# A change to a kernel

A Trainium2 kernel in Tile for eight cores. Each change is traced through the code before it is run; then its result is given, and at the end why.

## The inputs

From the reference program:

~~~python
D_MODEL = 1024
BATCH = 1
SEQ = 256
DEPTH = 2
GRID_W = 64
CTX_LEN = 256
N_HEADS = D_MODEL // 128
HEAD_DIM = 64
V_DIM = 2 * HEAD_DIM
QK_WIDTH = N_HEADS * 2 * HEAD_DIM
V_WIDTH = N_HEADS * V_DIM
F_GROUPS = 4
F_WIDTH = D_MODEL // 2
F_GROUP_DIM = F_WIDTH // F_GROUPS
IN_WIDTH = 2 * QK_WIDTH + V_WIDTH + F_WIDTH
Q_BLOCK = 128
ROPE_THETA = 10000.0
ROPE_AXIS_DIM = HEAD_DIM // 2
ROPE_HALF = ROPE_AXIS_DIM // 2
ATTN_SCALE = HEAD_DIM ** -0.5
N_EXPERTS = 16
N_GROUPS = 4
EXPERTS_PER_GROUP = N_EXPERTS // N_GROUPS
TOP_K = 2
D_EXPERT = D_MODEL // 2
EPS = 1e-6
kernel_name = "hybrid_diffattn_fourier_groupmoe_dit"
_drawn_inputs = setup_float32
def setup_float32(seed: int = 0) -> dict:
    key = jax.random.key(0)
    ks = jax.random.split(key, 24)
    f32 = jnp.float32
    L, D = DEPTH, D_MODEL
    nrm = lambda k, shape, s: jax.random.normal(k, shape, f32) * s
    return {
        "x": nrm(ks[0], (BATCH, SEQ, D), 1.0),
        "c": nrm(ks[1], (BATCH, D), 1.0),
        "ctx": nrm(ks[2], (BATCH, CTX_LEN, D), 1.0),
        "c_ctx": nrm(ks[3], (D,), 1.0),
        "w_ada": nrm(ks[4], (L, D, 6 * D), 0.5 * D ** -0.5),
        "b_ada": nrm(ks[5], (L, 6 * D), 0.02),
        "g_norm1": 1.0 + nrm(ks[6], (L, D), 0.02),
        "w_in": nrm(ks[7], (L, D, IN_WIDTH), D ** -0.5),
        "lam_qk": nrm(ks[8], (L, 4, HEAD_DIM), 0.1),
        "g_subln": 1.0 + nrm(ks[9], (L, V_DIM), 0.02),
        "w_attn_out": nrm(ks[10], (L, V_WIDTH, D), V_WIDTH ** -0.5),
        "w_four_out": nrm(ks[11], (L, F_WIDTH, D), F_WIDTH ** -0.5),
        "w_gate": nrm(ks[12], (L, D, 2 * D), D ** -0.5),
        "b_gate": nrm(ks[13], (L, 2 * D), 0.02),
        "w_out": nrm(ks[14], (L, D, D), D ** -0.5),
        "g_norm2": 1.0 + nrm(ks[15], (L, D), 0.02),
        "w_router": nrm(ks[16], (D, N_EXPERTS), D ** -0.5),
        "b_router": nrm(ks[17], (N_EXPERTS,), 0.01),
        "w_e_gate": nrm(ks[18], (L, N_EXPERTS, D, D_EXPERT), D ** -0.5),
        "w_e_up": nrm(ks[19], (L, N_EXPERTS, D, D_EXPERT), D ** -0.5),
        "w_e_down": nrm(ks[20], (L, N_EXPERTS, D_EXPERT, D), D_EXPERT ** -0.5),
        "g_final": 1.0 + nrm(ks[21], (D,), 0.02),
    }
def setup_float32(seed=0):
    import zlib
    import numpy as np
    out = dict(_drawn_inputs(seed))
    spreads = {}
    factors = {'g_norm1': 4.028, 'lam_qk': 3.019, 'g_subln': 3.098, 'b_gate': 4.179, 'g_final': 2.75}
    for name, (base, spread) in spreads.items():
        noise = np.random.default_rng([zlib.crc32(name.encode()), seed]).standard_normal(out[name].shape)
        drawn = base * np.exp(spread * noise) if base else spread * noise
        out[name] = __import__('jax').numpy.asarray(drawn.astype(out[name].dtype))
    for name, factor in factors.items():
        out[name] = (out[name] * factor).astype(out[name].dtype)
    return out
def setup_inputs():
    return {k: jnp.asarray(v).astype(jnp.bfloat16) for k, v in setup_float32(0).items()}
~~~

## The kernel

This version passes the check below. Parts that the changes do not touch are left out, as marked.

~~~python
import math
import numpy as np
import concourse.bass as bass
import concourse.tile as tile
from concourse import mybir
bf = mybir.dt.bfloat16
f32 = mybir.dt.float32
hp = mybir.dt.float16
ALU = mybir.AluOpType
ACT = mybir.ActivationFunctionType
AX = mybir.AxisListType
G = [list(range(8))]
R8 = ("core_a", "core_b", "hbm")
EPS = 1e-6
CAPS = (128, 80)
def input_shard_spec():
    return {
        "c": (None, R8),
        "x": (None, None, R8),
        "ctx": (None, None, R8),
        "g_norm1": (None, R8),
        "g_norm2": (None, R8),
# ... lines 23 to 33 left out
def host_tables():
# ... lines 35 to 37 left out
    C = np.zeros((128, 256), np.float32)
    S = np.zeros((128, 256), np.float32)
# ... lines 40 to 44 left out
        S[p] = np.sin(ang[:, ax, i]) * (-1.0 if half == 0 else 1.0)
# ... lines 46 to 49 left out
    CF, SF = np.cos(th) / math.sqrt(128), np.sin(th) / math.sqrt(128)
# ... lines 51 to 54 left out
    CL, SL = (np.cos(ph) / 16).astype(np.float32), (-np.sin(ph) / 16).astype(np.float32)
    L = np.stack([CL.reshape(2, 128, 256), SL.reshape(2, 128, 256)], 0).transpose(2, 1, 0, 3)
# ... lines 57 to 68 left out
def kernel(tc, ins, outs):
    nc = tc.nc
    import ml_dtypes
    C, S, perm, dft, L, tri, tie, iot, iotcol = host_tables()
# ... lines 73 to 83 left out
    with (
        tc.tile_pool(name="w", bufs=1) as W,
        tc.tile_pool(name="act", bufs=1) as A,
        tc.tile_pool(name="tmp", bufs=2) as T,
        tc.psum_pool(name="ps", bufs=1) as PS,
    ):
        def mm(shape, dt=f32):
            return PS.tile(shape, dt, name="mm", tag="mm", bufs=6)
        def tp(shape, dt=hp):
            return PS.tile(shape, dt, name="tp", tag="tp", bufs=2)
        def big(shape, nm, dt=hp):
            return A.tile(shape, dt, name=nm, tag="big", bufs=2)
        def t1(shape, nm, dt=hp):
            return T.tile(shape, dt, name=nm, tag="t1", bufs=4)
        def t2(shape, nm, dt=f32):
            return T.tile(shape, dt, name=nm, tag="t2", bufs=3)
        V, SC, GP, PE = nc.vector, nc.scalar, nc.gpsimd, nc.tensor
        cT = A.tile([128, 2], bf, name="cT")
        nc.sync.dma_start(out=cT[:, 0:1], in_=ins["c_ctx"].rearrange("(p o) -> p o", o=1))
        nc.sync.dma_start(out=cT[:, 1:2], in_=ins["c"].rearrange("o p -> p o"))
        xs = A.tile([128, 4, 128], bf, name="xs")
        ident = A.tile([128, 128], bf, name="ident")
        gn1 = A.tile([128, 2], bf, name="gn1")
        nc.scalar.dma_start(out=xs[:, 0:2, :], in_=ins["ctx"][0].rearrange("(t p) d -> p t d", p=128))
        nc.scalar.dma_start(out=xs[:, 2:4, :], in_=ins["x"][0].rearrange("(t p) d -> p t d", p=128))
        wada = [W.tile([128, 6144], bf, name="wada0", tag="wada")]
# ... lines 110 to 112 left out
        win = [W.tile([128, 8, 512], bf, name="win0", tag="win")]
        wgt = [W.tile([128, 8, 256], bf, name="wgt0", tag="wgt")]
        wao = [W.tile([128, 8, 128], bf, name=f"wao{l}") for l in range(2)]
        w4 = [W.tile([128, 8, 128], bf, name=f"w4{l}") for l in range(2)]
        wo = [W.tile([128, 8, 128], bf, name=f"wo{l}") for l in range(2)]
        weg = [W.tile([128, 2, 8, 512], bf, name=f"weg{l}", tag="weg", bufs=1) for l in range(1)]
        weu = [W.tile([128, 2, 8, 512], bf, name=f"weu{l}", tag="weu", bufs=1) for l in range(1)]
        wed = [W.tile([128, 2, 4, 1024], bf, name=f"wed{l}", tag="wed", bufs=1) for l in range(1)]
        def load_in(l, D, part=("qk", "vf")):
            src = ins["w_in"][l].rearrange("(k p) n -> p k n", p=128)
            if "qk" in part:
                for j in (1, 0):
                    D(win[l][:, :, j * 128:(j + 1) * 128], src[:, :, bass.ds(pid * 128 + j * 1024, 128)])
            if "vf" in part:
                D(win[l][:, :, 384:512], src[:, :, bass.ds((pid // 2) * 128 + 3072, 128)])
                D(win[l][:, :, 256:384], src[:, :, bass.ds(pid * 128 + 2048, 128)])
        def load_gate(l, D):
            src = ins["w_gate"][l].rearrange("(k p) n -> p k n", p=128)
            D(wgt[l][:, :, 0:128], src[:, :, own])
            D(wgt[l][:, :, 128:256], src[:, :, bass.ds(pid * 128 + 1024, 128)])
        def load_rest(l, D):
            D(wao[l][:], ins["w_attn_out"][l].rearrange("(k p) n -> p k n", p=128))
            s4 = ins["w_four_out"][l].rearrange("(k p) n -> p k n", p=64)
            D(w4[l][0:64], s4)
            D(w4[l][64:128], s4)
            D(wo[l][:], ins["w_out"][l].rearrange("(k p) n -> p k n", p=128))
        def load_down(l, D, e, n):
            c = slice(n * 512, (n + 1) * 512)
            D(wed[l][:, e, :, c], ins["w_e_down"][l, e].rearrange("(k p) n -> p k n", p=128)[:, :, c])
        def load_gate_up(l, D, e):
            D(weg[l][:, e], ins["w_e_gate"][l, e].rearrange("(k p) n -> p k n", p=128))
        def load_up(l, D, e):
            load_gate_up(l, D, e)
            D(weu[l][:, e], ins["w_e_up"][l, e].rearrange("(k p) n -> p k n", p=128))
        def load_down(l, D, e):
            D(wed[l][:, e], ins["w_e_down"][l, e].rearrange("(k p) n -> p k n", p=128))
        def hold(dma, trig):
            tc.add_manual_dep(dma.ins, trig.ins.name, mybir.DependencyInfo(mybir.DependencyClass.Sync, mybir.DependencyReason.DATA), reason="yields to what comes first")
            return dma
        probes = A.tile([1, 16], hp, name="probes")
        probed = []
        def arrived(ap):
            i = len(probed)
            probed.append(nc.sync.dma_start(out=probes[0:1, i:i + 1], in_=ap))
            trig = probed[-1]
            def load(out, src):
                d = nc.sync.dma_start(out=out, in_=src)
                tc.add_manual_dep(d.ins, trig.ins.name, mybir.DependencyInfo(mybir.DependencyClass.NoSync, mybir.DependencyReason.DATA), reason="queued behind")
            return load
        def behind(op, name):
            tc.add_manual_dep(op.ins, name, mybir.DependencyInfo(mybir.DependencyClass.NoSync, mybir.DependencyReason.DATA), reason="queued behind")
        def held(trig):
            return lambda out, src: hold(nc.sync.dma_start(out=out, in_=src), trig)
        k16 = A.tile([128, 128 + 1024 + 128 + 1152], hp, name="k16")
        k32 = A.tile([128, 512 + 16 + 9], f32, name="k32")
# ... lines 168 to 172 left out
        def weights1b(D):
            wgt.append(W.tile([128, 8, 256], bf, name="wgt1", tag="wgt"))
            load_gate(1, D)
            load_rest(1, D)
            weg.append(W.tile([128, 2, 8, 512], bf, name="weg1", tag="weg", bufs=1))
            weu.append(W.tile([128, 2, 8, 512], bf, name="weu1", tag="weu", bufs=1))
            wed.append(W.tile([128, 2, 4, 1024], bf, name="wed1", tag="wed", bufs=1))
            load_up(1, D, 0)
            load_down(1, D, 0)
        def small(name, shape, src, dt=bf):
            t = A.tile(shape, dt, name=name)
            nc.gpsimd.dma_start(out=t[:], in_=src)
            return t
        bgt = A.tile([128, 2, 2], bf, name="bgt")
        bada = A.tile([128, 2, 6], bf, name="bada")
# ... lines 188 to 198 left out
        wrf = A.tile([128, 16], f32, name="wrf")
        brf = A.tile([128, 16], f32, name="brf")
        nlam = A.tile([128, 2], f32, name="nlam")
        gs = A.tile([128, 2], f32, name="gs")
        bgh = A.tile([128, 2, 2], f32, name="bgh")
        g32 = A.tile([128, 1], f32, name="g32")
        def small_math(trig):
# ... lines 206 to 210 left out
            ls = A.tile([128, 4], f32, name="ls")
# ... lines 212 to 219 left out
        onesh = A.tile([128, 128], hp, name="onesh")
        V.memset(onesh[:], 1.0)
        vpid = nc.vector.partition_id()
        onesf = A.tile([128, 1], f32, name="onesf")
        V.memset(onesf[:], 1.0)
        identh = A.tile([128, 128], hp, name="identh")
        V.tensor_copy(identh[:], ident[:])
        mhalf = A.tile([128, 4], f32, name="mhalf")
        V.memset(mhalf[:], -0.5)
        shrz = A.tile([128, 8, 128], hp, name="shrz")
        GP.memset(shrz[:], 0.0)
        indz = A.tile([128, 2, 128], hp, name="indz")
        GP.memset(indz[:], 0.0)
        th = T.tile([128, 2], f32, name="th")
        SC.activation(th[:], cT[:], ACT.Tanh, scale=0.5)
        V.tensor_scalar(th[:], th[:], 0.5, 0.5, ALU.mult, ALU.add)
        sT = A.tile([128, 2], bf, name="sT")
        V.tensor_tensor(sT[:], th[:], cT[:], ALU.mult)
        def allgather(out_ap, in_ap, pattern, kind="repeat"):
            with tc.collective(replica_groups=G, shared_outs=[out_ap], sems=1) as cc:
                (recv,) = cc.sems
                inc = cc.remote_dma_broadcast_einops(out_ap, in_ap, remote_sem=recv, **{kind: pattern})
                sent = list(nc.all_instructions())[-1]
                cc.wait_inc(recv, inc, acquire=[out_ap])
            return sent
        def ada_send(l, chunks, tag):
            n = len(chunks)
            psr = mm([128, n * 16])
            for i, j in enumerate(chunks):
                for s in range(8):
                    c0 = i * 16 + s * 2
                    PE.matmul(psr[:, c0:c0 + 2], lhsT=wada[l][:, j * 1024 + s * 128:j * 1024 + (s + 1) * 128], rhs=sT[:], start=True, stop=True)
            snd = A.tile([128, 8, n, 2], f32, name="snd" + tag)
            done = V.tensor_copy(snd[:].rearrange("p s j t -> p j s t"), psr[:].rearrange("p (j s t) -> p j s t", j=n, s=8))
            if tag == "0":
                load_in(0, held(done), ("qk",))
            rcv = A.tile([128, 8, n * 2], f32, name="rcv" + tag)
            allgather(rcv[:], snd[:].rearrange("p s j t -> p s (j t)"), "R p S f -> S p R f", kind="rearrange")
            return l, chunks, tag, rcv
        def ada_recv(l, chunks, tag, rcv, after=None):
            n = len(chunks)
            m = A.tile([128, n, 2], f32, name="mada" + tag)
            red = V.tensor_reduce(m[:].rearrange("p j t -> p (j t)"), rcv[:].rearrange("p r f -> p f r"), AX.X, ALU.add)
            if after is not None:
                hold(red, after)
            V.tensor_tensor(m[:], m[:], bada[:, l, chunks[0]:chunks[0] + n].unsqueeze(2).broadcast_to([128, n, 2]), ALU.add)
            return {j: m[:, i] for i, j in enumerate(chunks)}
        def scale_of(sc, g, nm):
            a = A.tile([128, 2], f32, name=nm)
            V.tensor_scalar(a[:], sc, 1.0, g, ALU.add, ALU.mult)
            return a
        wvu = [A.tile([128, 8, 256], hp, name=f"wvu{l}", tag="wvu", bufs=1) for l in range(1)]
        def fold_turn(l, name):
            if l:
                wvu.append(A.tile([128, 8, 256], hp, name="wvu1", tag="wvu", bufs=1))
            SC.copy(wvu[l][:, :, 0:128], win[l][:, :, 256:384])
            wts = []
            for k in range(0, 8, 4):
                pt = tp([128, 4, 128], bf)
                for i in range(4):
                    t = PE.transpose(pt[:, i], win[l][:, k + i, 384:512], ident[:])
                    if name is not None:
                        behind(t, name)
                wt = t1([128, 4, 128], "wt", bf)
                SC.copy(wt[:], pt[:])
                wts.append(wt)
            return wts
        def fold_dft(l, wts, name):
            for k, wt in zip((0, 4), wts):
                pu = mm([128, 4, 128])
                for i in range(4):
                    d = PE.matmul(pu[:, i], lhsT=wt[:, i], rhs=dftc[:], start=True, stop=True)
                    if name is not None:
                        behind(d, name)
                V.tensor_copy(wvu[l][:, k:k + 4, 128:256], pu[:])
        xT = A.tile([128, 512], f32, name="xT")
        pt = tp([128, 512], bf)
        for t in range(4):
            PE.transpose(pt[:, t * 128:(t + 1) * 128], xs[:, t], ident[:])
        V.tensor_copy(xT[:], pt[:])
        def sumsq(xT_ap, n, dst):
            sq = t2([128, n], "sq")
            SC.activation(sq[:], xT_ap, ACT.Square)
            for t in range(n // 128):
                PE.matmul(dst(t), lhsT=sq[:, t * 128:(t + 1) * 128], rhs=onesf[:], start=True, stop=True)
        def rstd_of(ss, nt, nm, after=None):
            rc = A.tile([128, nt], f32, name="rc" + nm)
            V.tensor_scalar(rc[:], ss, 1.0 / 1024, EPS, ALU.mult, ALU.add)
            done = GP.tensor_tensor(rc[:], rc[:], mhalf[:, 0:nt], ALU.pow)
            if after is not None:
                behind(done, after.name)
            return rc
        def rstd_send(xT_ap, n, nm):
            nt = n // 128
            p1 = mm([128, nt])
            sumsq(xT_ap, n, lambda t: p1[:, t:t + 1])
            s1 = A.tile([128, nt], f32, name="s1" + nm, tag="s1")
            V.tensor_copy(s1[:], p1[:])
            s8 = A.tile([128, 8, nt], f32, name="s8" + nm, tag="s8")
            allgather(s8[:], s1[:], "R p f -> S p R f")
            return s8, nt, nm
        def rstd_recv(s8, nt, nm, after=None):
            ss = A.tile([128, nt], f32, name="ss" + nm)
            V.tensor_reduce(ss[:], s8[:].rearrange("p r f -> p f r"), AX.X, ALU.add)
            return rstd_of(ss[:], nt, nm, after)
        def rstd(xT_ap, n, nm):
            return rstd_recv(*rstd_send(xT_ap, n, nm))
        def rows(rc, nt, nm):
            rh = A.tile([128, nt], bf, name="rh" + nm, tag="rh")
            V.tensor_copy(rh[:], rc[:])
            rl = A.tile([128, nt], bf, name="rl" + nm, tag="rl")
            V.tensor_tensor(rl[:], rc[:], rh[:], ALU.subtract)
            rb = mm([128, nt * 128])
            for t in range(nt):
                for part in (rh, rl):
                    PE.matmul(rb[:, t * 128:(t + 1) * 128], lhsT=part[:, t:t + 1].broadcast_to([128, 128]), rhs=ident[:], start=part is rh, stop=part is rl)
            return rb
        def inverse(rc, nt, nm):
            ri = A.tile([128, nt], f32, name="ri" + nm)
            V.reciprocal(ri[:], rc[:])
            return ri
        def spread(rc, nm):
            rb = rows(rc, 4, nm)
            rs_ = A.tile([128, 512], f32, name="rbs" + nm, tag="rbs")
            SC.copy(rs_[:], rb[:])
            return rs_, inverse(rc, 4, nm)
        def norm1_first(a, sh, xr):
            h32 = t2([128, 512], "h32")
            hi = A.tile([128, 512], hp, name="hi0", tag="hhi")
# ... lines 349 to 357 left out
            lo = A.tile([128, 512], hp, name="lo0", tag="hlo")
# ... lines 359 to 363 left out
            D = arrived((hia[0:1, 0, 0:1]))
            D(k16[:], t_c16[:])
            D(k32[:], t_c32[:])
            D = arrived((loa[0:1, 0, 0:1]))
# ... lines 368 to 371 left out
        def shift_cols(sh, nm):
            sp4 = A.tile([128, 4], hp, name="sp4" + nm)
            V.tensor_copy(sp4[:, 0:2], sh)
            V.tensor_tensor(sp4[:, 2:4], sh, sp4[:, 0:2], ALU.subtract)
            out = A.tile([128, 8, 4], hp, name="shc" + nm)
            allgather(out[:], sp4[:], "R p f -> S p R f")
            return out
        def shift_rows(sh, nm):
            sh16 = A.tile([128, 2], hp, name="sh16" + nm)
            V.tensor_copy(sh16[:], sh)
            pt = tp([2, 128])
            PE.transpose(pt[:], sh16[:], identh[:])
            st = A.tile([2, 128], hp, name="str" + nm)
            V.tensor_copy(st[:], pt[:])
            allgather(shrz[0:2], st[:], "R p f -> S p R f")
        def scaled(xv, a, rbs, streams, nm):
            ua = t2([128, 256 * len(streams)], nm)
            for i, s in enumerate(streams):
                c = slice(i * 256, (i + 1) * 256)
                V.scalar_tensor_tensor(ua[:, c], xv[:, c], a[:, s:s + 1], rbs[:, s * 256:(s + 1) * 256], ALU.mult, ALU.mult)
            return ua
        def norm1_next(a, rbs, rinv):
            ua = scaled(xT[:], a, rbs, [0, 1], "ua")
            hi = A.tile([128, 512], hp, name="hi1", tag="hhi")
            SC.copy(hi[:], ua[:])
            lo = A.tile([128, 512], hp, name="lo1", tag="hlo")
            V.tensor_tensor(lo[:], ua[:], hi[:], ALU.subtract)
            hia = big([128, 8, 512], "hia")
            allgather(hia[:], hi[:], "R p f -> S p R f")
            rc = rstd(xT[:], 512, "n11")
            loa = big([128, 8, 512], "loa")
            allgather(loa[:], lo[:], "R p f -> S p R f")
            weights1b(arrived((loa[0:1, 0, 0:1])))
            return hia, loa, rc
        def layer(l, hT, loT, adas, rbs, rinv, rc1=None, shc=None):
            last = l == 1
            Tn = 256 if last else 512
            lo = 512 - Tn
            streams = [1] if last else [0, 1]
            if last:
                fold_dft(l, fold_turn(l, None), None)
            kp = mm([128, 512])
            for k in range(8):
                last_k = PE.matmul(kp[:], lhsT=win[l][:, k, 128:256], rhs=hT[:, k, :], start=k == 0, stop=False)
            if not last:
                wts = fold_turn(l, last_k.ins.name)
            qp = mm([128, Tn])
            for k in range(8):
                last_hi = PE.matmul(qp[:], lhsT=win[l][:, k, 0:128], rhs=hT[:, k, lo:512], start=k == 0, stop=False)
            if last:
                rho = A.tile([128, 4], f32, name="rho1")
                V.tensor_tensor(rho[:], rc1[:], rinv[:], ALU.mult)
            if not last:
                fold_dft(l, wts, last_hi.ins.name)
            vb = A.tile([128, 4, 256], hp, name=f"vb{l}", tag="vb")
            if last:
                wsp = mm([128, 2, 4])
                for j in range(2):
                    for k in range(8):
                        PE.matmul(wsp[:, j], lhsT=win[l][:, k, j * 128:(j + 1) * 128], rhs=shc[:, k], start=k == 0, stop=k == 7)
                ws4 = A.tile([128, 2, 4], f32, name="ws4")
                V.tensor_copy(ws4[:], wsp[:])
                wsh = A.tile([128, 2, 2], f32, name="wsh")
                V.tensor_tensor(wsh[:], ws4[:, :, 0:2], ws4[:, :, 2:4], ALU.add)
                shv = []
                for s in range(2):
                    n = 256 if s else 128
                    sv = mm([128, n])
                    for k in range(8):
                        PE.matmul(sv[:], lhsT=shc[:, k, s:s + 1].broadcast_to([128, 128]), rhs=wvu[l][:, k, 0:n], start=k == 0, stop=k == 7)
                    shv.append(A.tile([128, n], f32, name=f"shv{s}"))
                    SC.copy(shv[s][:], sv[:])
                rb = rows(rho, 4, "rho1")
                rhob = A.tile([128, 512], f32, name="rhob")
                SC.copy(rhob[:], rb[:])
            for t in range(4):
                n = 128 if (last and t < 2) else 256
                vp = mm([128, n])
                for k in range(8):
                    PE.matmul(vp[:], lhsT=hT[:, k, t * 128:(t + 1) * 128], rhs=wvu[l][:, k, 0:n], start=k == 0, stop=k == 7)
                if last:
                    V.scalar_tensor_tensor(vb[:, t, 0:n], vp[:], rho[:, t:t + 1], shv[t // 2][:, 0:n], ALU.mult, ALU.add)
                else:
                    (SC.copy if t % 2 else V.tensor_copy)(vb[:, t, 0:n], vp[:])
            for k in range(8):
                PE.matmul(kp[:], lhsT=win[l][:, k, 128:256], rhs=loT[:, k, :], start=False, stop=k == 7)
            for k in range(8):
                last_lo = PE.matmul(qp[:], lhsT=win[l][:, k, 0:128], rhs=loT[:, k, lo:512], start=False, stop=k == 7)
            gt = A.tile([128, 2, Tn], hp, name=f"gt{l}", tag="gt")
            def gates(js=(0, 1)):
                for j in js:
                    gp = mm([128, Tn])
                    for k in range(8):
                        PE.matmul(gp[:], lhsT=wgt[l][:, k, j * 128:(j + 1) * 128], rhs=hT[:, k, lo:512], start=k == 0, stop=k == 7)
                    if last:
                        gsp = mm([128, 2])
                        for k in range(8):
                            PE.matmul(gsp[:], lhsT=wgt[l][:, k, j * 128:(j + 1) * 128], rhs=shc[:, k, 1:4:2], start=k == 0, stop=k == 7)
                        gsb = A.tile([128, 2], f32, name=f"gsb{j}")
                        V.tensor_scalar(gsb[:], gsp[:], 0.5, None, ALU.mult)
                        V.tensor_tensor(gsb[:, 0:1], gsb[:, 0:1], gsb[:, 1:2], ALU.add)
                        V.tensor_tensor(gsb[:, 0:1], gsb[:, 0:1], bgh[:, l, j:j + 1], ALU.add)
                        gr_ = t2([128, Tn], "gr_")
                        V.tensor_tensor(gr_[:], gp[:], rhob[:, lo:512], ALU.mult)
                        SC.activation(gt[:, j], gr_[:], ACT.Tanh, bias=gsb[:, 0:1], scale=0.5)
                    else:
                        SC.activation(gt[:, j], gp[:], ACT.Tanh, bias=bgh[:, l, j:j + 1], scale=0.5)
            qk = {}
            for nm, ps_, o in (("k", kp, 0), ("q", qp, lo)):
                hi = A.tile([128, 512], hp, name=nm + "hi", tag=nm + "hi")
                low = A.tile([128, 512], hp, name=nm + "lo", tag=nm + "lo")
                n = 512 - o
                r2 = t1([128, 256], "r2", f32)
                if last:
                    sc_ = wsh[:, 0 if nm == "q" else 1]
                    kr = t2([128, 512], "kr")
                    V.tensor_tensor(kr[:, o:512], ps_[:], rhob[:, o:512], ALU.mult)
                    for i in range(o // 256, 2):
                        c = slice(i * 256, (i + 1) * 256)
                        SC.activation(hi[:, c], kr[:, c], ACT.Identity, bias=sc_[:, i:i + 1])
                        V.scalar_tensor_tensor(low[:, c], kr[:, c], sc_[:, i:i + 1], hi[:, c], ALU.add, ALU.subtract)
                    V.scalar_tensor_tensor(r2[:], kr[:, 256:512], sc_[:, 1:2], ropc, ALU.add, ALU.mult)
                else:
                    SC.copy(hi[:, o:512], ps_[:])
                    V.tensor_tensor(low[:, o:512], ps_[:], hi[:, o:512], ALU.subtract)
                    V.tensor_tensor(r2[:], ps_[:, n - 256:n], ropc, ALU.mult)
                rp = mm([128, 256])
                PE.matmul(rp[:], lhsT=permt, rhs=hi[:, 256:512], start=True, stop=False)
                PE.matmul(rp[:], lhsT=permt, rhs=low[:, 256:512], start=False, stop=True)
                r1 = t1([128, 256], "r1", f32)
# ... lines 502 to 506 left out
                if not last:
                    if nm == "k":
                        hold(V.tensor_scalar(bgh[:], bgt[:], 0.5, None, ALU.mult), last_lo)
                        ada_in = ada_send(0, [2, 3, 4, 5], "0b")
                        gates([0])
                    else:
                        gates([1])
                        small_math(turned)
            (khi, klo), (qhi, qlo) = qk["k"], qk["q"]
            oz = A.tile([128, Tn], hp, name=f"oz{l}", tag="oz")
            zp = mm([128, Tn // 2])
            for hf in range(2):
                s = 1 if last else hf
                for i in range(4):
                    tt, cs = i // 2, i % 2
                    c0 = hf * 128 if last else 0
                    w = 128 if last else 256
                    PE.matmul(zp[64 * hf:64 * hf + 64, :], lhsT=vb[:, 2 * s + tt, 128 + 64 * cs:192 + 64 * cs],
                              rhs=seq[:, tt, cs, c0:c0 + w], start=i == 0, stop=i == 3)
            zs = A.tile([128, Tn // 2], hp, name=f"zs{l}", tag="zs")
            SC.copy(zs[:], zp[:])
            za = A.tile([128, 8, Tn // 2], hp, name=f"za{l}", tag="za")
            allgather(za[:], zs[:], "R p f -> S p R f")
            if not last:
                wada.append(W.tile([128, 6144], bf, name="wada1", tag="wada"))
                arrived(za[0:1, 0, 0:1])(wada[1][:], ins["w_ada"][1])
            def scores(qt):
                nk = 512 if qt >= 2 else 256
                sm = T.tile([128, 2], f32, name="sm", bufs=4)
                p = T.tile([128, 2, 512], hp, name="p", tag="p", bufs=3)
                for m in range(2):
                    sp = mm([128, nk])
                    mr, qc = slice(64 * m, 64 * m + 64), slice(qt * 128, (qt + 1) * 128)
                    PE.matmul(sp[:], lhsT=qhi[mr, qc], rhs=khi[mr, 0:nk], start=True, stop=False)
                    PE.matmul(sp[:], lhsT=qhi[mr, qc], rhs=klo[mr, 0:nk], start=False, stop=False)
                    PE.matmul(sp[:], lhsT=qlo[mr, qc], rhs=khi[mr, 0:nk], start=False, stop=True)
                    mx = T.tile([128, 1], f32, name="mx", tag=f"mx{m}", bufs=3)
                    V.tensor_reduce(mx[:], sp[:], AX.X, ALU.max)
                    V.tensor_scalar(mx[:], mx[:], -0.125, None, ALU.mult)
                    SC.activation(p[:, m, 0:nk], sp[:], ACT.Exp, bias=mx[:], scale=0.125, accum_out=sm[:, m:m + 1])
                return qt, nk, sm, p
            def values(qt, nk, sm, p, so, es):
                cf = T.tile([128, 1], f32, name="cf", bufs=3)
# ... lines 550 to 553 left out
                V.scalar_tensor_tensor(es[:, qt % 2:qt % 2 + 1], sm[:, 0:1], EPS, sm[:, 0:1], ALU.mult, ALU.mult)
                pt = tp([128, nk])
                for j in range(nk // 128):
                    PE.transpose(pt[:, j * 128:(j + 1) * 128], a[:, j * 128:(j + 1) * 128], identh[:])
# ... lines 558 to 562 left out
                ob = T.tile([128, 128], f32, name="ob")
                SC.activation(ob[:], op[:], ACT.Square, scale=128 ** -0.5, accum_out=so[:, qt % 2:qt % 2 + 1])
                return op
            def normed(so, es, ops):
                first = GP.tensor_tensor(so[:], so[:], es[:], ALU.add)
                GP.tensor_tensor(so[:], so[:], mhalf[:, 0:2], ALU.pow)
                ons = []
                for j, op in enumerate(ops):
                    on = T.tile([128, 128], hp, name="on")
                    V.tensor_scalar(on[:], op[:], so[:, j:j + 1], None, ALU.mult)
                    ons.append(on)
                return first, ons
            def close(qt, on):
                po = tp([128, 128])
                PE.transpose(po[:], on[:], identh[:])
                V.tensor_scalar(oz[:, qt * 128 - lo:(qt + 1) * 128 - lo], po[:], gs[:, l:l + 1], None, ALU.mult)
            nt = Tn // 128
            ns = len(streams)
            mt = A.tile([128, Tn], hp, name=f"mt{l}", tag="mt")
            m2 = t1([128, Tn], "m2")
            oas, mtas = {}, {}
            def send_o(i):
                oas[i] = A.tile([128, 8, 256], hp, name=f"oa{l}{i}", tag="half", bufs=2)
                return allgather(oas[i][:], oz[:, i * 256:(i + 1) * 256], "R p f -> S p R f")
            def four():
                w = Tn // 2
                yf = [mm([128, w]), mm([128, w])]
                for hf in range(2):
                    for r in range(8):
                        PE.matmul(yf[hf][:], lhsT=w4[l][64 * hf:64 * hf + 64, r], rhs=za[64 * hf:64 * hf + 64, r], start=r == 0, stop=r == 7)
                for hf in range(2):
                    c = slice(hf * w, (hf + 1) * w)
                    V.scalar_tensor_tensor(m2[:, c], gt[:, 1, c], 1.0, yf[hf][:], ALU.add, ALU.mult)
            def merge(i):
                c = slice(i * 256, (i + 1) * 256)
                ya = mm([128, 256])
                for r in range(8):
                    PE.matmul(ya[:], lhsT=wao[l][:, r], rhs=oas[i][:, r], start=r == 0, stop=r == 7)
                m1 = t1([128, 256], "m1")
                V.scalar_tensor_tensor(m1[:], gt[:, 0, c], 1.0, ya[:], ALU.add, ALU.mult)
                done = V.tensor_tensor(mt[:, c], m1[:], m2[:, c], ALU.add)
                mtas[i] = A.tile([128, 8, 256], hp, name=f"mta{l}{i}", tag="half", bufs=2)
                allgather(mtas[i][:], mt[:, c], "R p f -> S p R f")
                return done
            qts = list(range(lo // 128, 4))
            n, st, ops, ons = len(qts), {}, {}, {}
            sent = None
            for i in range(n + 3):
                if i < n:
                    st[i] = scores(qts[i])
                j = i - 2
                if 0 <= j < n:
                    if j % 2 == 0:
                        so = T.tile([128, 2], f32, name="so")
                        es = T.tile([128, 2], f32, name="es")
                    ops[j] = values(*st[j], so, es)
                    if j % 2:
                        first, ons[j // 2] = normed(so, es, [ops[j - 1], ops[j]])
                        if sent is not None:
                            behind(first, sent.name)
                j = i - 3
                if 0 <= j < n and j % 2 == 1:
                    close(qts[j - 1], ons[j // 2][0])
                    close(qts[j], ons[j // 2][1])
                    sent = send_o(j // 2)
                    if not last and j == 1:
                        load_gate_up(l, arrived(oas[0][0:1, 0, 0:1]), 0)
            if last:
                gates()
            four()
            mdone = merge(0)
            if not last:
                ada_in1 = ada_send(1, [0, 1, 2, 3, 4, 5], "1")
                adas[0].update(ada_recv(*ada_in, after=mdone))
            ada = adas[l]
            a2 = scale_of(ada[4], gn2[:, l:l + 1], f"a2{l}")
            ga1 = A.tile([128, 2], f32, name=f"ga1h{l}", tag="ga1h")
            V.tensor_scalar(ga1[:], ada[2], 0.5, None, ALU.mult)
            cap = CAPS[l]
            xv = xT[:, lo:512]
            lgp = [None]
            h2 = A.tile([128, Tn], hp, name=f"h2{l}", tag="hhi")
            h2l = A.tile([128, Tn], hp, name=f"h2l{l}", tag="hlo")
            def finish_up(i):
                s, c = streams[i], slice(i * 256, (i + 1) * 256)
                up = mm([128, 256])
                for r in range(8):
                    PE.matmul(up[:], lhsT=wo[l][:, r], rhs=mtas[i][:, r], start=r == 0, stop=r == 7)
                V.scalar_tensor_tensor(xv[:, c], up[:], ga1[:, s:s + 1], xv[:, c], ALU.mult, ALU.add)
            def finish(i):
                s, c = streams[i], slice(i * 256, (i + 1) * 256)
                if lgp[0] is None:
                    lgp[0] = mm([128, nt, 17])
                sumsq(xv[:, c], 256, lambda t: lgp[0][:, 2 * i + t, 16:17])
                ua = t2([128, 256], "ua2")
                V.scalar_tensor_tensor(ua[:], xv[:, c], a2[:, s:s + 1], rbs[:, s * 256:(s + 1) * 256], ALU.mult, ALU.mult)
                SC.copy(h2[:, c], ua[:])
                V.tensor_tensor(h2l[:, c], ua[:], h2[:, c], ALU.subtract)
                for t in range(2 * i, 2 * i + 2):
                    for part in (h2, h2l):
                        PE.matmul(lgp[0][:, t, 0:16], lhsT=part[:, t * 128:(t + 1) * 128], rhs=wrb[:], start=part is h2, stop=part is h2l)
            if not last:
                merge(1)
            finish_up(0)
            if not last:
                finish(0)
            sw = A.tile([128, ns * 16], f32, name=f"sw{l}")
# ... lines 670 to 673 left out
            swa = A.tile([128, 8, ns * 16], f32, name=f"swa{l}", tag="swa")
            allgather(swa[:], sw[:], "R p f -> S p R f")
            shift_rows(ada[3], f"h2{l}")
            swr = A.tile([128, ns * 16], f32, name=f"swr{l}")
            if not last:
                finish_up(1)
            finish(ns - 1)
            F = nt * 17
            lgs = A.tile([128, F], f32, name=f"lgs{l}", tag="lgs")
            V.tensor_copy(lgs[:], lgp[0][:].rearrange("p t e -> p (t e)"))
            lga = A.tile([128, 8, F], f32, name=f"lga{l}", tag="lga")
            allgather(lga[:], lgs[:], "R p f -> S p R f")
            ph = tp([128, nt, 128])
            for t in range(nt):
                PE.transpose(ph[:, t], h2[:, t * 128:(t + 1) * 128], identh[:])
            V.tensor_reduce(swr[:], swa[:].rearrange("p r f -> p f r"), AX.X, ALU.add)
            hn = A.tile([128, nt, 128], hp, name=f"hn{l}", tag="hn")
# ... lines 691 to 693 left out
            D = arrived((hna[0:1, 0, 0, 0:1]))
# ... lines 695 to 700 left out
            if not last:
                win.append(W.tile([128, 8, 512], bf, name="win1", tag="win"))
                load_in(1, D)
            lgr = A.tile([128, F], f32, name=f"lgr{l}", tag="lgr")
# ... lines 705 to 710 left out
            lg = A.tile([128, nt, 16], f32, name=f"lg{l}", tag="lg")
# ... lines 712 to 714 left out
            aff = A.tile([128, nt, 16], f32, name=f"aff{l}", tag="aff")
            SC.activation(aff[:], lg[:], ACT.Tanh, scale=0.5)
            ng = nt * 4
            sel = A.tile([128, ng, 4], f32, name=f"sel{l}", tag="sel")
            V.tensor_tensor(sel[:].rearrange("p (t g) e -> p t (g e)", t=nt), aff[:], brf[:].unsqueeze(1).broadcast_to([128, nt, 16]), ALU.add)
            hi2 = T.tile([128, ng, 2], f32, name="hi2")
            lo2 = T.tile([128, ng, 2], f32, name="lo2")
            V.tensor_tensor(hi2[:], sel[:, :, 0:2], sel[:, :, 2:4], ALU.max)
            V.tensor_tensor(lo2[:], sel[:, :, 0:2], sel[:, :, 2:4], ALU.min)
            sum2 = T.tile([128, ng, 2], f32, name="sum2")
            top2 = T.tile([128, ng, 1], f32, name="top2")
            low2 = T.tile([128, ng, 1], f32, name="low2")
            gsx = T.tile([128, ng, 1], f32, name="gsx")
# ... lines 728 to 734 left out
            gmax = T.tile([128, nt, 1], f32, name="gmax")
            gs4 = gsx[:].rearrange("p (t g) o -> p t (g o)", g=4)
            V.tensor_reduce(gmax[:], gs4, AX.X, ALU.max)
            ing = T.tile([128, ng, 1], f32, name="ing")
            V.tensor_tensor(ing[:].rearrange("p (t g) o -> p t (g o)", g=4), gs4, gmax[:].broadcast_to([128, nt, 4]), ALU.is_equal)
            msk = A.tile([128, ng, 4], f32, name=f"msk{l}", tag="msk")
            V.tensor_tensor(msk[:], sel[:], top2[:].broadcast_to([128, ng, 4]), ALU.is_ge)
            mkh = A.tile([128, nt, 16], hp, name=f"mkh{l}", tag="mkh")
# ... lines 743 to 749 left out
            kown = A.tile([128, nt, 2], f32, name=f"kown{l}", tag="kown")
            V.scalar_tensor_tensor(kown[:], mkh[:, :, own2], -1024.0, pos[:, :, own2], ALU.mult, ALU.add)
            rho2 = A.tile([128, nt], f32, name=f"rho2{l}")
            GP.tensor_tensor(rho2[:], rc2[:], rinv[:, 4 - nt:4], ALU.mult)
            keyh = A.tile([128, nt, 16], hp, name=f"keyh{l}", tag="keyh")
            gate = A.tile([128, nt, 16], f32, name=f"gate{l}", tag="gate")
            wsum = T.tile([128, nt, 1], f32, name="wsum")
            gownt = A.tile([128, nt, 2], hp, name=f"gown{l}", tag="gown")
            ncol = A.tile([2, 2], f32, name=f"ncol{l}")
            def streams_of_slots(after):
                if last:
                    hold(V.memset(ncol[:], 0.0), after)
                else:
                    pn = mm([128, 16])
                    for t in range(2):
                        PE.matmul(pn[:], lhsT=onesh[:], rhs=mkh[:, t], start=t == 0, stop=t == 1)
                    hold(V.tensor_scalar(ncol[:], pn[0:2, own2], sgn2, None, ALU.mult), after)
            def weights(after):
                hold(V.tensor_scalar(aff[:], aff[:], 0.5, 0.5, ALU.mult, ALU.add), after)
                V.tensor_tensor(gate[:], mkh[:], aff[:], ALU.mult)
                V.tensor_reduce(wsum[:], gate[:], AX.X, ALU.add)
                V.tensor_tensor(wsum[:], wsum[:], rho2[:].unsqueeze(2), ALU.mult)
                V.reciprocal(wsum[:], wsum[:])
                V.tensor_tensor(gownt[:], gate[:, :, own2], wsum[:].broadcast_to([128, nt, 2]), ALU.mult)
            cnt = A.tile([128, 1], f32, name=f"cnt{l}", tag="cnt")
            cnti = A.tile([128, 1], mybir.dt.int32, name=f"cnti{l}", tag="cnti")
            def late(after):
                hold(V.scalar_tensor_tensor(keyh[:], mkh[:], -1024.0, pos[:], ALU.mult, ALU.add), after)
                pc = mm([128, 16])
                for t in range(nt):
                    count = PE.matmul(pc[:], lhsT=onesh[:], rhs=mkh[:, t], start=t == 0, stop=t == nt - 1)
                    if t == 0:
                        hold(count, after)
                V.tensor_reduce(cnt[:], pc[:], AX.X, ALU.max)
                V.tensor_copy(cnti[:], cnt[:])
            def moe_pass(p):
                S = A.tile([128, nt, 2, cap], hp, name=f"S{l}{p}", tag="vb")
# ... lines 787 to 796 left out
                xg = A.tile([128, 8, 2, cap], hp, name=f"xg{l}{p}", tag="za")
# ... lines 798 to 810 left out
                gsl = A.tile([cap, 2], f32, name=f"gsl{l}{p}", tag="gsl")
                V.tensor_scalar(gsl[:], pgs[:], 0.5, None, ALU.mult)
                SG = A.tile([128, 16, Tn], hp, name=f"SG{l}{p}", tag="SG")
                yrs = {}
                hes = {}
                def expand(e):
                    he = T.tile([128, 4, cap], hp, name="he")
# ... lines 818 to 831 left out
                def contract(e):
                    yn = T.tile([cap, 8, 128], hp, name="yn")
# ... lines 834 to 842 left out
                    yrs[e] = T.tile([cap, 8, 128], hp, name="yr")
                    allgather(yrs[e][:], yn[:], "R p S f -> S p R f", kind="rearrange")
                nr = 8 // nt
                def slots(e, groups):
                    for g_ in groups:
                        bc = tp([128, nr, nt, 128])
                        for i in range(nr):
                            for t in range(nt):
                                ee = 2 * (g_ * nr + i) + e
                                behind(PE.transpose(bc[:, i, t], keyh[:, t, ee:ee + 1].broadcast_to([128, 128]), identh[:]), shut[e])
                        sg = SG[:].rearrange("p (r two) n -> p two r n", two=2)[:, e, g_ * nr:(g_ + 1) * nr]
                        V.tensor_scalar(sg, bc[:].rearrange("p r t n -> p r (t n)"), iotc[:, l, p:p + 1], None, ALU.is_equal)
# ... lines 855 to 882 left out
        def final(rbs, rinv):
            xv = xT[:, 256:512]
            fo = A.tile([128, 256], hp, name="fo")
# ... lines 886 to 890 left out
            fn = A.tile([128, 256], hp, name="fn")
# ... lines 892 to 895 left out
            rhof = A.tile([128, 2], f32, name="rhof")
            V.tensor_tensor(rhof[:], rcf[:], rinv[:, 2:4], ALU.mult)
            fr = W.tile([128, 2, 8, 128], bf, name="fr", tag="wgt")
# ... lines 899 to 903 left out
        rc0 = rstd(xT[:], 512, "n10")
# ... lines 905 to 908 left out
        hia, loa = norm1_first(a1, ada0[0], xr0)
        rbs = A.tile([128, 512], f32, name="rbsA", tag="rbs")
        SC.copy(rbs[:], rb0[:])
        adas = [ada0]
        rbs, rinv, shc = layer(0, hia, loa, adas, rbs, inverse(rc0, 4, "A"))
        a1 = scale_of(adas[1][1], gn1[:, 1:2], "a11")
        hia, loa, rc1 = norm1_next(a1, rbs, rinv)
        layer(1, hia, loa, adas, rbs, rinv, rc1, shc)
~~~

## The check

Each version is built for the chip and then run in the instruction-level simulator with its race detector on. The run must end, and the outputs must be finite and agree with the reference within bounds. A version can fail by a data race, a semaphore race, a deadlock, NaN or inf, wrong values, a read of memory that it has not written, or a refusal by the build. The simulator fills memory that was never written with NaN and refuses most reads of bytes that still belong to an earlier tile. Tile gives a tile its slot at its first write; tiles of one tag take their slots in the order in which the code first writes them, while other ready work may be reordered; a deadlock over slots is found when the kernel is built. The race detector takes semaphore waits and drains, with what follows from them, as order. Queue order serves between TensorE's matmuls and transposes, except in the row-tile case below; on another engine it does not order a compute instruction's write after an earlier compute instruction's read, whatever the distance. It also counts as data races, when nothing orders them, two engines on one PSUM bank and 32-partition quadrant, reads included; two matmuls from different row tiles of one tiling mode into one bank and quadrant; and two Pool instructions in which different Q7 cores both read or both write the same 16 partitions, the cores being counted from each operand's start partition. A wait on an engine's compute instruction covers its earlier compute instructions. Most reads of SBUF or PSUM bytes last written under another tensor's name are refused, padding included.

## Change 1, to the kernel above

~~~diff
--- before.py
+++ after.py
@@ -151,6 +151,7 @@
             return dma
         probes = A.tile([1, 16], hp, name="probes")
         probed = []
+        hcopy, reduced = [], []
         def arrived(ap):
             i = len(probed)
             probed.append(nc.sync.dma_start(out=probes[0:1, i:i + 1], in_=ap))
@@ -178,7 +179,6 @@
             weu.append(W.tile([128, 2, 8, 512], bf, name="weu1", tag="weu", bufs=1))
             wed.append(W.tile([128, 2, 4, 1024], bf, name="wed1", tag="wed", bufs=1))
             load_up(1, D, 0)
-            load_down(1, D, 0)
         def small(name, shape, src, dt=bf):
             t = A.tile(shape, dt, name=name)
             nc.gpsimd.dma_start(out=t[:], in_=src)
@@ -281,7 +281,9 @@
                     if name is not None:
                         behind(t, name)
                 wt = t1([128, 4, 128], "wt", bf)
-                SC.copy(wt[:], pt[:])
+                turned = SC.copy(wt[:], pt[:])
+                if l:
+                    behind(turned, hcopy[-1].ins.name)
                 wts.append(wt)
             return wts
         def fold_dft(l, wts, name):
@@ -320,7 +322,7 @@
             return s8, nt, nm
         def rstd_recv(s8, nt, nm, after=None):
             ss = A.tile([128, nt], f32, name="ss" + nm)
-            V.tensor_reduce(ss[:], s8[:].rearrange("p r f -> p f r"), AX.X, ALU.add)
+            reduced.append(V.tensor_reduce(ss[:], s8[:].rearrange("p r f -> p f r"), AX.X, ALU.add))
             return rstd_of(ss[:], nt, nm, after)
         def rstd(xT_ap, n, nm):
             return rstd_recv(*rstd_send(xT_ap, n, nm))
@@ -393,14 +395,17 @@
         def norm1_next(a, rbs, rinv):
             ua = scaled(xT[:], a, rbs, [0, 1], "ua")
             hi = A.tile([128, 512], hp, name="hi1", tag="hhi")
-            SC.copy(hi[:], ua[:])
+            for i in range(2):
+                c = slice(i * 256, (i + 1) * 256)
+                hcopy.append(SC.copy(hi[:, c], ua[:, c]))
             lo = A.tile([128, 512], hp, name="lo1", tag="hlo")
             V.tensor_tensor(lo[:], ua[:], hi[:], ALU.subtract)
             hia = big([128, 8, 512], "hia")
             allgather(hia[:], hi[:], "R p f -> S p R f")
-            rc = rstd(xT[:], 512, "n11")
+            sent = rstd_send(xT[:], 512, "n11")
             loa = big([128, 8, 512], "loa")
-            allgather(loa[:], lo[:], "R p f -> S p R f")
+            lsent = allgather(loa[:], lo[:], "R p f -> S p R f")
+            rc = rstd_recv(*sent, lsent)
             weights1b(arrived((loa[0:1, 0, 0:1])))
             return hia, loa, rc
         def layer(l, hT, loT, adas, rbs, rinv, rc1=None, shc=None):
@@ -430,7 +435,7 @@
                     for k in range(8):
                         PE.matmul(wsp[:, j], lhsT=win[l][:, k, j * 128:(j + 1) * 128], rhs=shc[:, k], start=k == 0, stop=k == 7)
                 ws4 = A.tile([128, 2, 4], f32, name="ws4")
-                V.tensor_copy(ws4[:], wsp[:])
+                behind(V.tensor_copy(ws4[:], wsp[:]), reduced[-1].ins.name)
                 wsh = A.tile([128, 2, 2], f32, name="wsh")
                 V.tensor_tensor(wsh[:], ws4[:, :, 0:2], ws4[:, :, 2:4], ALU.add)
                 shv = []
@@ -458,24 +463,28 @@
             for k in range(8):
                 last_lo = PE.matmul(qp[:], lhsT=win[l][:, k, 0:128], rhs=loT[:, k, lo:512], start=False, stop=k == 7)
             gt = A.tile([128, 2, Tn], hp, name=f"gt{l}", tag="gt")
-            def gates(js=(0, 1)):
+            def gate_mm(j, gp, gsp=None):
+                for k in range(8):
+                    PE.matmul(gp, lhsT=wgt[l][:, k, j * 128:(j + 1) * 128], rhs=hT[:, k, lo:512], start=k == 0, stop=k == 7)
+                if last:
+                    for k in range(8):
+                        PE.matmul(gsp, lhsT=wgt[l][:, k, j * 128:(j + 1) * 128], rhs=shc[:, k, 1:4:2], start=k == 0, stop=k == 7)
+            def gate_post(j, gp, gsp=None):
+                if last:
+                    gsb = A.tile([128, 2], f32, name=f"gsb{j}")
+                    V.tensor_scalar(gsb[:], gsp, 0.5, None, ALU.mult)
+                    V.tensor_tensor(gsb[:, 0:1], gsb[:, 0:1], gsb[:, 1:2], ALU.add)
+                    V.tensor_tensor(gsb[:, 0:1], gsb[:, 0:1], bgh[:, l, j:j + 1], ALU.add)
+                    gr_ = t2([128, Tn], "gr_")
+                    V.tensor_tensor(gr_[:], gp, rhob[:, lo:512], ALU.mult)
+                    SC.activation(gt[:, j], gr_[:], ACT.Tanh, bias=gsb[:, 0:1], scale=0.5)
+                else:
+                    SC.activation(gt[:, j], gp, ACT.Tanh, bias=bgh[:, l, j:j + 1], scale=0.5)
+            def gates(js):
                 for j in js:
                     gp = mm([128, Tn])
-                    for k in range(8):
-                        PE.matmul(gp[:], lhsT=wgt[l][:, k, j * 128:(j + 1) * 128], rhs=hT[:, k, lo:512], start=k == 0, stop=k == 7)
-                    if last:
-                        gsp = mm([128, 2])
-                        for k in range(8):
-                            PE.matmul(gsp[:], lhsT=wgt[l][:, k, j * 128:(j + 1) * 128], rhs=shc[:, k, 1:4:2], start=k == 0, stop=k == 7)
-                        gsb = A.tile([128, 2], f32, name=f"gsb{j}")
-                        V.tensor_scalar(gsb[:], gsp[:], 0.5, None, ALU.mult)
-                        V.tensor_tensor(gsb[:, 0:1], gsb[:, 0:1], gsb[:, 1:2], ALU.add)
-                        V.tensor_tensor(gsb[:, 0:1], gsb[:, 0:1], bgh[:, l, j:j + 1], ALU.add)
-                        gr_ = t2([128, Tn], "gr_")
-                        V.tensor_tensor(gr_[:], gp[:], rhob[:, lo:512], ALU.mult)
-                        SC.activation(gt[:, j], gr_[:], ACT.Tanh, bias=gsb[:, 0:1], scale=0.5)
-                    else:
-                        SC.activation(gt[:, j], gp[:], ACT.Tanh, bias=bgh[:, l, j:j + 1], scale=0.5)
+                    gate_mm(j, gp[:])
+                    gate_post(j, gp[:])
             qk = {}
             for nm, ps_, o in (("k", kp, 0), ("q", qp, lo)):
                 hi = A.tile([128, 512], hp, name=nm + "hi", tag=nm + "hi")
@@ -530,6 +539,8 @@
             if not last:
                 wada.append(W.tile([128, 6144], bf, name="wada1", tag="wada"))
                 arrived(za[0:1, 0, 0:1])(wada[1][:], ins["w_ada"][1])
+            else:
+                load_down(1, arrived(za[0:1, 0, 0:1]), 0)
             def scores(qt):
                 nk = 512 if qt >= 2 else 256
                 sm = T.tile([128, 2], f32, name="sm", bufs=4)
@@ -584,15 +595,15 @@
             def send_o(i):
                 oas[i] = A.tile([128, 8, 256], hp, name=f"oa{l}{i}", tag="half", bufs=2)
                 return allgather(oas[i][:], oz[:, i * 256:(i + 1) * 256], "R p f -> S p R f")
-            def four():
-                w = Tn // 2
-                yf = [mm([128, w]), mm([128, w])]
+            w = Tn // 2
+            def four_mm(yf):
                 for hf in range(2):
                     for r in range(8):
-                        PE.matmul(yf[hf][:], lhsT=w4[l][64 * hf:64 * hf + 64, r], rhs=za[64 * hf:64 * hf + 64, r], start=r == 0, stop=r == 7)
+                        PE.matmul(yf[:, hf, 0:w], lhsT=w4[l][64 * hf:64 * hf + 64, r], rhs=za[64 * hf:64 * hf + 64, r], start=r == 0, stop=r == 7)
+            def four_post(yf):
                 for hf in range(2):
                     c = slice(hf * w, (hf + 1) * w)
-                    V.scalar_tensor_tensor(m2[:, c], gt[:, 1, c], 1.0, yf[hf][:], ALU.add, ALU.mult)
+                    V.scalar_tensor_tensor(m2[:, c], gt[:, 1, c], 1.0, yf[:, hf, 0:w], ALU.add, ALU.mult)
             def merge(i):
                 c = slice(i * 256, (i + 1) * 256)
                 ya = mm([128, 256])
@@ -610,6 +621,14 @@
             for i in range(n + 3):
                 if i < n:
                     st[i] = scores(qts[i])
+                if i == n - 1 and last:
+                    gpt, yft = mm([128, 2, Tn]), mm([128, 2, w + 2])
+                    for j in range(2):
+                        gate_mm(j, gpt[:, j], yft[:, j, w:w + 2])
+                    four_mm(yft)
+                if i == 2 and not last:
+                    yft = mm([128, 2, w])
+                    four_mm(yft)
                 j = i - 2
                 if 0 <= j < n:
                     if j % 2 == 0:
@@ -620,6 +639,11 @@
                         first, ons[j // 2] = normed(so, es, [ops[j - 1], ops[j]])
                         if sent is not None:
                             behind(first, sent.name)
+                    if j == 1:
+                        if last:
+                            for g_ in range(2):
+                                gate_post(g_, gpt[:, g_], yft[:, g_, w:w + 2])
+                        four_post(yft)
                 j = i - 3
                 if 0 <= j < n and j % 2 == 1:
                     close(qts[j - 1], ons[j // 2][0])
@@ -627,12 +651,8 @@
                     sent = send_o(j // 2)
                     if not last and j == 1:
                         load_gate_up(l, arrived(oas[0][0:1, 0, 0:1]), 0)
-            if last:
-                gates()
-            four()
             mdone = merge(0)
             if not last:
-                ada_in1 = ada_send(1, [0, 1, 2, 3, 4, 5], "1")
                 adas[0].update(ada_recv(*ada_in, after=mdone))
             ada = adas[l]
             a2 = scale_of(ada[4], gn2[:, l:l + 1], f"a2{l}")
@@ -663,6 +683,7 @@
                         PE.matmul(lgp[0][:, t, 0:16], lhsT=part[:, t * 128:(t + 1) * 128], rhs=wrb[:], start=part is h2, stop=part is h2l)
             if not last:
                 merge(1)
+                ada_in1 = ada_send(1, [0, 1, 2, 3, 4, 5], "1")
             finish_up(0)
             if not last:
                 finish(0)
~~~

### Trace

1. Hunks in order.
   - `hcopy, reduced` lists are added.
   - `weights1b` loses `load_down(1, D, 0)`.
   - `fold_turn` puts its ScalarE copy `behind` `hcopy[-1]` when `l` is 1.
   - `rstd_recv` records its reduce.
   - `norm1_next` copies `hi` in two halves, and splits `rstd` so that the `loa` gather goes out before the receive.
   - `ws4`'s copy gets a queue edge.
   - `gates` is split into `gate_mm` and `gate_post`.
   - `load_down` for layer 1 is issued after `za` is probed.
   - `four` becomes `four_mm`/`four_post` on one PSUM tile `yf[:, hf, 0:w]` instead of two tiles.
   - The attention loop calls these early, with tiles `gpt` and `yft` of tag `mm`.
   - `ada_send(1, ...)` moves after `merge(1)`.

2. The `hi` halves. `SC.copy(hi[:, c], ua[:, c])` runs with c = 0:256 and 256:512, which covers all 512 columns. `lo` subtracts the whole `hi` and the gather reads the whole `hi`. Both are ordinary tracked reads, so all bytes are written under the name `hi1` before use.

3. Can the queue edges make a cycle? `turned` in layer 1 follows `hcopy[-1]`, a copy traced earlier in `norm1_next`, on the same ScalarE. `ws4` follows `reduced[-1]`. At that point the last append is the `n11` reduce, which is earlier in program order and also on VectorE. `rstd_recv(*sent, lsent)` passes `lsent` as `after`, and `rstd_of` uses `after.name`. `allgather` returns an instruction, whose `.name` is already used that way by `behind(first, sent.name)`. All three edges point backwards, so by themselves, slots apart, they add no cycle. `turned` inside `fold_turn` is local, so the layer's own `turned` for `small_math` is not replaced.

4. `load_down(1, arrived(za[0:1, 0, 0:1]), 0)`. `load_down` in its last definition takes `(l, D, e)`, which matches. `wed[1]` was appended in `weights1b`, before layer 1, so the index exists. Its single slot is freed by layer 0's readers, which are traced earlier. The visible `arrived` calls are two in `norm1_first`, one in `weights1b`, one each for `wada1`, `oas` and the new one, and one per layer on `hna`: eight of the 16 columns of `probes`. Any callers in omitted lines are not counted.

5. Tile sizes. With `last`, Tn = 256 and w = 128, so `gpt` is 2 × 256 × 4 = 2048 bytes, one bank exactly, and `yft` is 2 × 130 × 4 = 1040 bytes. In layer 0, w = 256 and `yft` is 2 × 256 × 4 = 2048 bytes, again one bank. Each matmul output stays in one bank: legal.

6. Slots of `mm` (6). Layer 0: at i = 2 the order is the two `sp` of `scores(2)`, `yft`, then whatever `values(0)` takes. At i = 3 it is two `sp`, then `values(1)`, and `four_post(yft)` frees `yft`. Held over that span are `yft` and two `op` tiles, while the `sp` tiles drain through VectorE and ScalarE. Layer 1, n = 2: at i = 1 `gpt` and `yft` are taken, and two `op` follow at i = 2 and 3, for four long-lived tiles. That fits in six. Part of `values` is left out, but no printed line makes a circle.

7. Closure variable `w`. The earlier `zp` loop also assigns `w` (128 or 256), but `w = Tn // 2` comes after it and gives 256 in layer 0 and 128 in layer 1. `m2[:, c]` covers hf·w to (hf+1)·w, the full Tn. `gt[:, 1]` is written by `gates([1])` in layer 0 and by `gate_post(1)` just before `four_post` in layer 1.

8. Accumulate bits in the shared banks. In layer 1 the `gpt` groups run one after the other: j = 0 finishes k = 7 before j = 1 starts. `start=True` for the second group clears the bank's bits but not data, and the first group adds nothing more. In `yft` the order is the `gsp` columns 128:130 and 258:260, then the `four` columns, each group closed before the next. Were the matmuls in queue order, values would be right.

9. Does queue order suffice inside `four_mm`? The line is `PE.matmul(yf[:, hf, 0:w], lhsT=w4[l][64 * hf:64 * hf + 64, r], rhs=za[64 * hf:64 * hf + 64, r], ...)`. For hf = 0 the operands start at partition 0 with K = 64, which is row tile 0. For hf = 1 they start at partition 64, which is row tile 64. Both are of the same 64-row tiling. The output is 128 partitions, so all four quadrants, in each case.
   - Layer 0, hf = 0, r = 0..7 writes columns 0:256 of `yft`, bytes 0 to 1023 of the bank.
   - hf = 1, r = 0..7 writes columns 256:512, bytes 1024 to 2047 of the same bank.

10. Was it so before? The removed line was `yf = [mm([128, w]), mm([128, w])]`: two tiles, hence two banks, one per row tile. The removed separation is what kept the two row tiles apart.

11. Is there any wait between hf = 0, r = 7 and hf = 1, r = 0? Both are TensorE instructions issued back to back, and nothing in between reads `yft`. `four_post` comes only after all sixteen. The Trainium skill's PSUM page says that different row tiles cannot access one bank at the same time, and that two TensorE writes from different row tiles of one mode into one bank and quadrant raise a collision. Tile leaves TensorE pairs to queue order. The check accepts queue order for TensorE except across row tiles, so disjoint columns do not help.

12. Would reordering remove it? Any schedule of the sixteen matmuls still has row-tile-0 and row-tile-64 writes to one bank with no semaphore between. In layer 1 the same holds with columns 0:128 and 130:258. The `gsp` matmuls before them use K = 128, not the 64-row mode, and give no separation between the two halves.

13. Other neighbours. `zp` also shares a bank between halves, but there the contraction is 128 rows and the outputs are partitions 0:64 and 64:128, so the two are column tiles in different quadrants. `scores` gives each `m` its own `sp`, so row tiles 0 and 64 stay in separate banks.

14. `ada_send(1, ...)` moved: `psr` is 96 columns, `wada[1]` is loaded after `za`, and `snd1`/`rcv1` keep their names. Any consumer of `ada_in1` lies after the new place, later in the layer, in lines partly left out.

15. Weighing. No build refusal or slot cycle follows from the printed lines. The certain fault is in layer 0's `four_mm`: two row tiles write one PSUM bank in the same quadrants with nothing ordering them, on every schedule. The forecast is a data race report at that place.

Verdict before the run: it fails with a data race (chance of passing: 4 in 100).

### Result

The version failed with a data race.

~~~text
concourse.bass_interp.WorkerRaceCondition: Worker process crashed during simulation: 1 (exit code 1), 2 (exit code 1), 3 (exit code 1), 4 (exit code 1), 5 (exit code 1), 6 (exit code 1), 7 (exit code 1), 8 (exit code 1)
Worker 1 raised bass_rust.PsumBankConflict: PSUM bank conflict (core 0): PE WRITE(mm_572) and the earlier PE WRITE(mm_572) both use PSUM bank 5, partitions 0-31, and nothing orders them: the earlier instruction is PE instruction #400 and engine PE is only synchronized with PE instructions through #376. PSUM collision: two Tensor Engine matmuls from different row tiles (stationary operands at SBUF partitions 0 and 64, tiling mode 64x128) write the same PSUM bank quadrant (partitions 0-127 and 0-127) without ordering. The PE array runs different row tiles of one tiling mode concurrently; on trn2 [cut]
Prior Instruction I-580 :  PE Matmult out=[dt.float32@mm_572_set:[[512, 128], [1, 256]]] in=[dt.float16@za0_508_set+1792:[[2048, 64], [1, 256]], dt.bfloat16@w40_126_set+896:[[1024, 64], [1, 128]]] start_tensor_calc=False stop_tensor_calc=True tile_size=(64, 128) tile_position=(0, 0) ldweights=False  layer=timed_kernel
Current Instruction I-581 :  PE Matmult out=[dt.float32@mm_572_set+256:[[512, 128], [1, 256]]] in=[dt.float16@za0_508_set+131072:[[2048, 64], [1, 256]], dt.bfloat16@w40_126_set+65536:[[1024, 64], [1, 128]]] start_tensor_calc=True stop_tensor_calc=False tile_size=(64, 128) tile_position=(64, 0) ldweights=False  layer=timed_kernel
Prior Instruction Traceback:
File "kernel.py", line 934, in kernel
rbs, rinv, shc = layer(0, hia, loa, adas, rbs, inverse(rc0, 4, "A"))
File "kernel.py", line 631, in layer
four_mm(yft)
File "kernel.py", line 602, in four_mm
PE.matmul(yf[:, hf, 0:w], lhsT=w4[l][64 * hf:64 * hf + 64, r], rhs=za[64 * hf:64 * hf + 64, r], sta
~~~

## Trying a fix

Steps 9 to 11 found this fault: I-580 and I-581, row tiles 0 and 64 of mode 64x128, write `mm_572` in bank 5 unordered. Each half of `four_mm` needs its own bank again, in both layers, while the early issue and the two-part split stay.

~~~diff
--- before.py
+++ after.py
@@ -600,9 +600,9 @@
                 for hf in range(2):
                     for r in range(8):
-                        PE.matmul(yf[:, hf, 0:w], lhsT=w4[l][64 * hf:64 * hf + 64, r], rhs=za[64 * hf:64 * hf + 64, r], start=r == 0, stop=r == 7)
+                        PE.matmul(yf[hf][:, 0:w], lhsT=w4[l][64 * hf:64 * hf + 64, r], rhs=za[64 * hf:64 * hf + 64, r], start=r == 0, stop=r == 7)
             def four_post(yf):
                 for hf in range(2):
                     c = slice(hf * w, (hf + 1) * w)
-                    V.scalar_tensor_tensor(m2[:, c], gt[:, 1, c], 1.0, yf[:, hf, 0:w], ALU.add, ALU.mult)
+                    V.scalar_tensor_tensor(m2[:, c], gt[:, 1, c], 1.0, yf[hf][:, 0:w], ALU.add, ALU.mult)
             def merge(i):
                 c = slice(i * 256, (i + 1) * 256)
@@ -623,10 +623,10 @@
                     st[i] = scores(qts[i])
                 if i == n - 1 and last:
-                    gpt, yft = mm([128, 2, Tn]), mm([128, 2, w + 2])
+                    gpt, yft = mm([128, 2, Tn]), [mm([128, w + 2]), mm([128, w + 2])]
                     for j in range(2):
-                        gate_mm(j, gpt[:, j], yft[:, j, w:w + 2])
+                        gate_mm(j, gpt[:, j], yft[j][:, w:w + 2])
                     four_mm(yft)
                 if i == 2 and not last:
-                    yft = mm([128, 2, w])
+                    yft = [mm([128, w]), mm([128, w])]
                     four_mm(yft)
                 j = i - 2
@@ -643,5 +643,5 @@
                         if last:
                             for g_ in range(2):
-                                gate_post(g_, gpt[:, g_], yft[:, g_, w:w + 2])
+                                gate_post(g_, gpt[:, g_], yft[g_][:, w:w + 2])
                         four_post(yft)
                 j = i - 3
~~~

Two live tiles never share a bank, so row tiles 0 and 64 now write apart. Layer 0 holds two `yft` tiles and up to two `op` tiles beside two `sp`: six slots. Layer 1 holds `gpt`, two `yft` and two `op`: five. The `gsp` columns still share banks with 64-row matmuls, but their mode differs. Left-out users of `mm` and later parts never reached by the failed run remain the risk; a pass is likelier. Chance of passing: 82 in 100.

The patched version passed the check.

The run confirms that one bank per row tile removes the report, with both layers' slots fitting; it was not run on a chip. The patch cures the fault and keeps the early issue, at the price of one more `mm` slot while the halves are live. The forecast's counts of `op` tiles as `mm` slots rest on left-out lines. No other printed place needs mending.

## Why change 1 failed

The rule comes from the message and from the Trainium skill's PSUM page: different row tiles of one tiling mode must not write one bank and quadrant at once, and disjoint columns do not help. Before the change, `yf = [mm([128, w]), mm([128, w])]` kept them apart. A chip would be harmed: that page measures error 1004 from four fp32 columns per matmul upwards, and here there are 256.

The trace in hindsight. The forecast was right, and steps 9 to 11 decided it.

Step 4's count, "eight of the 16 columns", holds, but it misplaces one call: the one it puts in `weights1b` stands in `norm1_next`, as the argument passed to `weights1b`, which changes nothing in the count. Recounted, the 1040 and 2048 bytes in step 5 and the columns 130:258 in step 12 hold too.

Steps 6 and 14 rested partly on left-out lines; the patched version, holding one more `mm` tile in each layer, settles the slot doubt of step 6. The failing version stopped in layer 0, so layer 1's conflict was never reached.

To carry over. When matmuls whose operands start at different SBUF partitions (here 0 and 64, contraction 64) are moved into one PSUM tile, check that row tiles of one tiling mode do not write the same bank and quadrant without a wait between them. A bank for each row tile is the simple way; separate columns and TensorE queue order do not keep them apart.
